# A change to a kernel

A Trainium2 kernel in raw Bass. Each change is traced through the code before it is run; then its result is given, and at the end why.

## The inputs

From the reference program:

~~~python
D_MODEL = 1024
BATCH = 1
SEQ = 512
DEPTH = 1
DEC_BATCH = 1
DEC_SEQ = 1024
PAST_LEN = 128
HEAD_DIM = 64
HQ_A = 8
HKV_A = 2
H_B = 8
D_MIX = (HQ_A + H_B) * HEAD_DIM
SPLITS = (HQ_A * HEAD_DIM,
          HQ_A * HEAD_DIM + HKV_A * HEAD_DIM,
          HQ_A * HEAD_DIM + 2 * HKV_A * HEAD_DIM,
          HQ_A * HEAD_DIM + 2 * HKV_A * HEAD_DIM + H_B * HEAD_DIM,
          HQ_A * HEAD_DIM + 2 * HKV_A * HEAD_DIM + 2 * H_B * HEAD_DIM)
D_IN = HQ_A * HEAD_DIM + 2 * HKV_A * HEAD_DIM + 3 * H_B * HEAD_DIM
WINDOW = 128
BLK = 128
ROPE_THETA = 500000.0
ROT_DIM = HEAD_DIM // 4
GRID_W = 64
NA_ROWS = 8
NA_COLS = 16
NA_QROWS = 2
N_COLBLK = GRID_W // NA_COLS
KEY_COLS = 2 * NA_COLS
N_EXPERTS = 16
CAP_FACTOR = 2
D_EXPERT = 2 * D_MODEL
RMS_EPS = 1e-6
NEG_INF = -1e30
kernel_name = "hymba_window_natten_ec_moe_encoder"
_drawn_inputs = setup_inputs
def setup_inputs(seed: int = 0) -> dict:
    key = jax.random.key(seed)
    ks = jax.random.split(key, 16)
    f32 = jnp.float32
    nrm = lambda k, shape, s: jax.random.normal(k, shape, f32) * s
    return {
        "x_prompt": nrm(ks[0], (BATCH, SEQ, D_MODEL), 1.0),
        "x_sample": nrm(ks[1], (DEC_BATCH, DEC_SEQ, D_MODEL), 1.0),
        "g_attn": 1.0 + nrm(ks[2], (DEPTH, D_MODEL), 0.01),
        "w_in": nrm(ks[3], (DEPTH, D_MODEL, D_IN), D_MODEL ** -0.5),
        "g_out_a": 1.0 + nrm(ks[4], (DEPTH, HQ_A * HEAD_DIM), 0.01),
        "g_out_b": 1.0 + nrm(ks[5], (DEPTH, H_B * HEAD_DIM), 0.01),
        "sink_a": nrm(ks[6], (DEPTH, HQ_A), 0.5),
        "rpb_b": nrm(ks[7], (DEPTH, H_B, 2 * NA_ROWS - 1, 2 * NA_COLS - 1), 0.1),
        "w_out": nrm(ks[8], (DEPTH, D_MIX, D_MODEL), D_MIX ** -0.5),
        "g_ffn": 1.0 + nrm(ks[9], (DEPTH, D_MODEL), 0.01),
        "w_router": nrm(ks[10], (DEPTH, D_MODEL, N_EXPERTS), D_MODEL ** -0.5),
        "w_gate": nrm(ks[11], (DEPTH, N_EXPERTS, D_MODEL, D_EXPERT), D_MODEL ** -0.5),
        "w_up": nrm(ks[12], (DEPTH, N_EXPERTS, D_MODEL, D_EXPERT), D_MODEL ** -0.5),
        "w_down": nrm(ks[13], (DEPTH, N_EXPERTS, D_EXPERT, D_MODEL), D_EXPERT ** -0.5),
        "g_final": 1.0 + nrm(ks[14], (D_MODEL,), 0.01),
    }
def setup_inputs(seed=0):
    import zlib
    import numpy as np
    out = dict(_drawn_inputs(seed))
    spreads = {}
    factors = {'g_attn': 3.62,
     'g_out_a': 7.271,
     'g_out_b': 17.638,
     'sink_a': 64.0,
     'g_ffn': 6.211,
     'g_final': 32.886}
    for name, (base, spread) in spreads.items():
        noise = np.random.default_rng([zlib.crc32(name.encode()), seed]).standard_normal(out[name].shape)
        drawn = base * np.exp(spread * noise) if base else spread * noise
        out[name] = __import__('jax').numpy.asarray(drawn.astype(out[name].dtype))
    for name, factor in factors.items():
        out[name] = (out[name] * factor).astype(out[name].dtype)
    return out
~~~

## The kernel

This version passes the check below. Parts that the changes do not touch are left out, as marked.

~~~python
import numpy as np
from contextlib import ExitStack
import concourse.bass as bass
from concourse import mybir
F32 = mybir.dt.float32
F32R = mybir.dt.float32r
BF16 = mybir.dt.bfloat16
U32 = mybir.dt.uint32
ACT = mybir.ActivationFunctionType
ALU = mybir.AluOpType
AX = mybir.AxisListType
P = 128
D = 1024
DT = D // P
S_TOK, P_TOK = 1024, 512
TOK = S_TOK + P_TOK
TILES = TOK // P
S_TILES = S_TOK // P
GROUP = 512
G_TILES = GROUP // P
GROUPS = TOK // GROUP
HD = 64
ROT_HALF = 8
GRID_W = 64
KEY_ROWS = 8
QA, KA, QB, KB = 4, 1, 4, 4
V_CHUNKS = 5
# ... lines 28 to 34 stand in the diff
EXPERTS = 16
DF = 2048
FT = DF // P
# ... lines 38 to 46 stand in the diff
def buffers(nc, ctx):
    def sb(name, shape, dt=F32):
        return ctx.enter_context(nc.sbuf_tensor(name, shape, dt))
    def ps(name, shape, dt=F32):
        return ctx.enter_context(nc.psum_tensor(name, shape, dt))
    def sem(name):
        return ctx.enter_context(nc.semaphore(name))
    return sb, ps, sem
def three_pass(nc, out, stationary, moving, first, last):
    (sh, sl), (mh, ml) = stationary, moving
    nc.tensor.matmul(out, sh, mh, start=first, stop=False)
    nc.tensor.matmul(out, sh, ml, start=False, stop=False)
    return nc.tensor.matmul(out, sl, mh, start=False, stop=last)
START = 1
REFINE = 6
def inverse_root(dve, step, done, ss, rt, tmp, out, scale):
    mean, sq, corr = tmp
    dve.reciprocal(out, rt).then_inc(step, 1)
    dve.tensor_scalar(mean, ss, scale, EPS, ALU.mult, ALU.add).then_inc(step, 1)
    dve.wait_ge(step, done + 2)
    dve.tensor_tensor(sq, out, out, ALU.mult).then_inc(step, 1)
    dve.wait_ge(step, done + 3)
    dve.tensor_tensor(corr, sq, mean, ALU.mult).then_inc(step, 1)
    dve.wait_ge(step, done + 4)
    dve.tensor_scalar(sq, corr, -0.5, 1.5, ALU.mult, ALU.add).then_inc(step, 1)
# ... lines 72 to 77 stand in the diff
        sb, ps, sem = buffers(nc, ctx)
        X_SLOTS, W_SLOTS, AHEAD = 2, 3, 2
        x = sb("pj_x", [P, X_SLOTS, D])
        xn = sb("pj_xn", [P, D])
# ... lines 82 to 95 stand in the diff
        cos = sb("pj_cos", [P, GROUP])
# ... lines 97 to 103 stand in the diff
        w_in = [sem(f"pj_w_in{i}") for i in range(W_SLOTS)]
        table_in = sem("pj_table_in")
        squared = sem("pj_squared")
        root = sem("pj_root")
        refined = sem("pj_refined")
        normed = sem("pj_normed")
        transposed = sem("pj_transposed")
        hi_x = sem("pj_hi_x")
        lo_x = sem("pj_lo_x")
        hi_w = sem("pj_hi_w")
# ... lines 114 to 298 stand in the diff
KEY_COL = [0, 8, 24, 32]
BIAS_STRIPS = [0, 1, 3]
NEAR_KEYS = 12 * K_COLS
V_ROWS = P // K_COLS
NEAR_ROWS = [(0, 0, 12), (8, 4, 12), (0, 0, 8)]
GRID_H = [16, 16, 8]
V_TILES = [(0, V_ROWS * i) for i in range(4)] + [(S_TOK, V_ROWS * i) for i in range(2)]
class Window:
    def __init__(self, tile, first_key, keys, mask_at):
        self.window = True
        self.tile, self.first_key, self.keys, self.mask_at = tile, first_key, keys, mask_at
class Near:
    def __init__(self, number, kind, strip):
        self.window = False
        self.number, self.kind, self.strip = number, kind, strip
        self.group = 0 if kind < 2 else S_TOK
# ... lines 315 to 323 stand in the diff
        for b in range(tiles):
            lo, hi = max(b - 1, 0), min(b + 1, tiles - 1)
            window.append(Window(first + b, first + lo, (hi - lo + 1) * P, (lo - b + 1) * P))
    near = [Near(3 * strip + kind, kind, strip) for strip in range(STRIPS) for kind in range(3)]
    lead = 2
    turns = [b for pair in zip(window[lead:], near) for b in pair]
    return window[:lead] + turns + near[len(window) - lead:]
def attend(nc, d, keep):
    ctx = ExitStack()
    with ctx:
        sb, ps, sem = buffers(nc, ctx)
        blocks = attention_blocks()
        units = [(b, pair, bi) for bi, b in enumerate(blocks) for pair in range(PAIRS)]
        N = len(units)
        window_units = [sum(x[0].window for x in units[:u]) for u in range(N)]
        near_start = {b.number: PAIRS * bi for bi, b in enumerate(blocks) if not b.window}
        PROBS, STATS, FLIPS, OUTS, BIASES, V_SLOTS = 6, 4, 6, 2, 3, 2 * len(V_TILES)
# ... lines 341 to 344 left out
        bias = sb("at_bias", [P, BIASES, 2 * PAIRS, NEAR_KEYS])
# ... lines 346 to 349 left out
        ident = sb("at_ident", [P, P])
# ... lines 351 to 359 left out
        out_ps = [ps(f"at_out{i}", [P, 512]) for i in range(OUTS)]
        v_ps = [ps(f"at_v{i}", [P, 512]) for i in range(2)]
        const_in = sem("at_const_in")
# ... lines 363 to 376 left out
        v_turned = sem("at_v_turned")
        v_copied = sem("at_v_copied")
# ... lines 379 to 383 left out
        def _(sp):
            def load_bias(n):
                b = blocks[near_start[n] // PAIRS]
                slot, strip = n % BIASES, BIAS_STRIPS.index(1 if b.strip == 2 else b.strip)
                sp.dma_start(bias[:, slot, :, 0:b.keys],
                             d["near_bias"][b.kind, strip][:, :, 0:b.keys]).then_inc(bias_in[slot], 16)
                sp.dma_start(mask[:, slot, 0:b.keys],
                             d["near_mask"][b.kind, b.strip][:, 0:b.keys]).then_inc(bias_in[slot], 16)
            sp.dma_start(ident[:], d["ident"]).then_inc(const_in, 16)
            sp.dma_start(band[:], d["band"]).then_inc(const_in, 16)
            sp.dma_start(sink[:], d["sink"]).then_inc(const_in, 16)
            for n in range(BIASES):
                load_bias(n)
            for bi, b in enumerate(blocks):
# ... lines 398 to 400 left out
                else:
                    rows = d["o_grid"][(b.group // GRID_W) + b.q_row:(b.group // GRID_W) + b.q_row + Q_ROWS,
                                       b.strip * Q_COLS:(b.strip + 1) * Q_COLS, 512:1024]
                    sp.dma_start(rows, o[:, bi % 2, :]).then_inc(stored[bi % 2], 16)
# ... lines 405 to 409 left out
        def _(pool):
            def mask_bias(n):
                slot, keys = n % BIASES, blocks[near_start[n] // PAIRS].keys
                pool.wait_ge(bias_in[slot], 32 * (n // BIASES + 1))
                pool.tensor_tensor(bias[:, slot, :, 0:keys], bias[:, slot, :, 0:keys],
                                   mask[:, slot, 0:keys].unsqueeze(1).broadcast_to([P, 2 * PAIRS, keys]),
                                   ALU.add).then_inc(masked, 1)
            def stage_v(n):
                strip, i = divmod(n, len(V_TILES))
                t0 = V_TILES[i][0] + V_TILES[i][1] * GRID_W
# ... lines 420 to 426 stand in the diff
            for u in range(N):
                for n in step_of:
                    if u == (step_of[n - 2] + 1 if n >= 2 else 0):
                        stage_v(n)
                for n in near_start:
                    if u == (near_start[n - BIASES] + PAIRS + 2 if n >= BIASES else len(V_TILES)):
# ... lines 433 to 438 left out
        def _(act):
            for u in range(N + 1):
                if u < N:
                    b, r = units[u][0], u % STATS
                    act.wait_ge(bounded, u + 1)
                    for h in range(2):
                        p = probs[:, (2 * u + h) % PROBS, 0:b.keys]
                        act.activation(p, p, ACT.Exp, bias=neg_top[:, r, h:h + 1],
                                       accum_out=sums[:, r, h:h + 1]).then_inc(exped, 1)
# ... lines 448 to 464 left out
        def _(dve):
# ... lines 466 to 468 left out
            for u in range(N + 2):
# ... lines 470 to 497 left out
                if 1 <= u < N + 1:
# ... lines 499 to 512 left out
                    dve.tensor_copy(flipped[:, (2 * v + 1) % FLIPS, 0:keys],
                                    flip_ps[1][:, 0:keys]).then_inc(copied[1], 1)
                if u >= 2:
# ... lines 516 to 521 left out
                    if b.window:
                        dst = o[:, bi % 2, :].rearrange("p (h c e) -> p h c e", h=2, c=PAIRS)[:, :, pair, :]
                    else:
                        dst = o[:, bi % 2, pair * P:(pair + 1) * P].rearrange("p (h e) -> p h e", h=2)
                    own = out_ps[v % OUTS][:, 0:2 * (P + HD)].rearrange("p (h x) -> p h x", h=2)[:, :, 0:HD]
                    dve.tensor_tensor(dst, own,
                                      rden[:, r, :].unsqueeze(2).broadcast_to([P, 2, HD]),
                                      ALU.mult).then_inc(scaled, 1)
        @block.tensor
        def _(pe):
            pe.wait_ge(const_in, 48)
            for u in range(N + 2):
                if u < N:
                    b, pair, bi = units[u]
                    for h in range(2):
                        if u >= 1:
# ... lines 538 to 550 stand in the diff
                    for h in range(2):
                        pe.wait_ge(exped, 2 * v + h + 1)
                        if v >= 1:
                            pe.wait_ge(copied[h], v)
                        for c in range(0, units[v][0].keys, P):
                            last = nc.tensor.transpose(flip_ps[h][:, c:c + P],
                                                       probs[:, (2 * v + h) % PROBS, c:c + P], ident[:])
                        last.then_inc(flipped_ps, 1)
                if u >= 2:
                    v = u - 2
                    b, pair, bi = units[v]
                    if not b.window and pair == 0:
                        pe.wait_ge(v_copied, len(V_TILES) * (b.strip + 1))
                    if v >= OUTS:
                        pe.wait_ge(scaled, v - OUTS + 1)
                    for h in range(2):
                        pe.wait_ge(copied[h], v + 1)
# ... lines 568 to 574 stand in the diff
                            last = nc.tensor.matmul(out_ps[v % OUTS][:, h * P:(h + 1) * P],
                                                    flipped[:, (2 * v + h) % FLIPS, i * P:(i + 1) * P],
                                                    values, start=i == 0, stop=i == tiles - 1)
                    last.then_inc(weighed, 1)
                if u in v_step:
                    n = v_step[u]
                    if n >= 2:
                        pe.wait_ge(v_copied, n - 1)
                    pe.wait_ge(v_staged, PAIRS * (n + 1))
                    for c in range(PAIRS):
                        last = nc.tensor.transpose(v_ps[n % 2][:, c * P:(c + 1) * P], v_stage[:, n % 2, c, :],
                                                   ident[:])
                    last.then_inc(v_turned, 1)
EARLY_ROUNDS = {TILES - 2: 2, TILES - 1: 3, TILES: 2}
def take_best(dve, route, steps, done, prompt, r):
    found, placed, dropped = steps
    first, width = (PROMPT_AT, P_TOK) if prompt else (0, S_TOK)
    part, c = slice(first, first + EXPERTS), slice(8 * r, 8 * r + 8)
    rows, other = (route.rows[part, i, 0:width] for i in (r % 2, 1 - r % 2))
    if done:
        dve.wait_ge(dropped, done)
    dve.max(route.best[part, c], rows).then_inc(found, 1)
    dve.wait_ge(found, done + 1)
    dve.max_index(route.at[part, c], route.best[part, c], rows).then_inc(placed, 1)
    dve.match_replace(other, route.best[part, c], rows, -2.0).then_inc(dropped, 1)
def mix(nc, d, route):
    ctx = ExitStack()
    with ctx:
        sb, ps, sem = buffers(nc, ctx)
        HALF = D // 2
        w = sb("mx_w", [P, DT, D])
        w_hi = sb("mx_w_hi", [P, DT, D], F32R)
        w_lo = sb("mx_w_lo", [P, DT, D], F32R)
# ... lines 608 to 610 left out
        ident = sb("mx_ident", [P, P])
        eps = sb("mx_eps", [P, 1])
# ... lines 613 to 620 left out
        junk = sb("mx_junk", [P, D], BF16)
        ss1, rt1, rs1 = (sb(f"mx_{n}1", [P, 2]) for n in ("ss", "rt", "rs"))
        ss2, rt2, rs2 = (sb(f"mx_{n}2", [P, 1]) for n in ("ss", "rt", "rs"))
# ... lines 624 to 626 left out
        bank = [ps(f"mx_ps{i}", [P, 512]) for i in range(8)]
        const_in = sem("mx_const_in")
        late_in = sem("mx_late_in")
        w_in = [sem(f"mx_w_in{i}") for i in range(DT)]
        ready = sem("mx_ready")
        o_in = [sem(f"mx_o_in{i}") for i in range(2)]
        x_in = [sem(f"mx_x_in{i}") for i in range(2)]
        hi_w, lo_w = sem("mx_hi_w"), sem("mx_lo_w")
        squared = sem("mx_squared")
        root1, root2 = sem("mx_root1"), sem("mx_root2")
        refined = sem("mx_refined")
# ... lines 638 to 878 left out
    def __init__(self, sem, at_f, bank):
        self.steps = [sem(f"ch_{n}") for n in ("found", "placed", "dropped")]
        self.floated, self.turned, self.done = sem("ch_floated"), sem("ch_turned"), sem("ch_done")
        self.at_f, self.bank = at_f, bank
    READY = 6
def choose(dve, route, ch):
    early = sum(EARLY_ROUNDS.values())
# ... lines 886 to 892 left out
    at, best = ch.bank
# ... lines 894 to 902 left out
    at, best = ch.bank
# ... lines 904 to 907 left out
WIDE = 512
# ... lines 909 to 911 left out
W_COLS = ROWS4 * WIDE
UP_CHUNKS = 4 * QUARTERS
W_CHUNKS = UP_CHUNKS + HALVES * FT // ROWS4
def experts(nc, d, route):
    ctx = ExitStack()
    with ctx:
        sb, ps, sem = buffers(nc, ctx)
        SLOTS, AHEAD = 4, 3
        w = sb("ex_w", [P, SLOTS, W_COLS])
        w_hi = sb("ex_w_hi", [P, SLOTS, W_COLS], F32R)
        w_lo = sb("ex_w_lo", [P, SLOTS, W_COLS], F32R)
        ident = sb("ex_ident", [P, P])
# ... lines 924 to 952 left out
        turn_ps = [ps(f"ex_turn_ps{i}", [P, WIDE]) for i in range(2)]
        y_ps = [down_ps, up_ps]
        ch = Choice(sem, sb("ch_at_f", [ROWS, S_CAP]), [down_ps[0], down_ps[1]])
        const_in = sem("ex_const_in")
        w_in = [sem(f"ex_w_in{i}") for i in range(SLOTS)]
        hi_w = sem("ex_hi_w")
        lo_w = sem("ex_lo_w")
        chunk_done = sem("ex_chunk_done")
# ... lines 961 to 965 left out
        x_turned, hi_x, lo_x = sem("ex_x_turned"), sem("ex_hi_x"), sem("ex_lo_x")
# ... lines 967 to 1040 left out
            def split(n0, c):
                act.wait_ge(w_in[c % SLOTS], n0 * (16 // SLOTS) + 16 * (c // SLOTS + 1))
                act.activation(w_hi[:, c % SLOTS, :], w[:, c % SLOTS, :], ACT.Copy).then_inc(hi_w, 1)
# ... lines 1044 to 1092 left out
            def split(n0, c):
                dve.wait_ge(hi_w, n0 + c + 1)
                dve.tensor_tensor(w_lo[:, c % SLOTS, :], w[:, c % SLOTS, :], w_hi[:, c % SLOTS, :].bitcast(F32),
                                  ALU.subtract).then_inc(lo_w, 1)
# ... lines 1097 to 1223 left out
def finish(nc, d):
    ctx = ExitStack()
    with ctx:
        sb, ps, sem = buffers(nc, ctx)
        gain = sb("fi_gain", [P, D])
        eps = sb("fi_eps", [P, 1])
        x = sb("fi_x", [P, TILES, D])
        junk = sb("fi_junk", [P, D], BF16)
        ss, rt, rs = (sb(f"fi_{n}", [P, TILES]) for n in ("ss", "rt", "rs"))
        tmp = sb("fi_tmp", [P, 3])
        const_in, eps_set = sem("fi_const_in"), sem("fi_eps_set")
        x_in = [sem(f"fi_x_in{t}") for t in range(TILES)]
        stored = sem("fi_stored")
        squared, root, refined, normed = sem("fi_squared"), sem("fi_root"), sem("fi_refined"), sem("fi_normed")
# ... lines 1238 to 1249 left out
        def _(pool):
            pool.memset(eps[:], EPS).then_inc(eps_set, 1)
        @block.scalar
        def _(act):
            act.wait_ge(eps_set, 1)
            for t in range(TILES):
                act.wait_ge(x_in[t], 16)
                act.wait_ge(squared, t)
                act.activation(junk[:], x[:, t, :], ACT.Square, accum_out=ss[:, t:t + 1]).then_inc(squared, 1)
                act.wait_ge(squared, t + 1)
                act.activation(rt[:, t:t + 1], ss[:, t:t + 1], ACT.Sqrt, bias=eps[:],
                               scale=1.0 / D).then_inc(root, 1)
        @block.vector
        def _(dve):
            dve.wait_ge(const_in, 16)
            for t in range(TILES):
                dve.wait_ge(root, t + 1)
                inverse_root(dve, refined, t * REFINE, ss[:, t:t + 1], rt[:, t:t + 1],
                             [tmp[:, i:i + 1] for i in range(3)], rs[:, t:t + 1], 1.0 / D)
                dve.scalar_tensor_tensor(out=x[:, t, :], in0=x[:, t, :], scalar=rs[:, t:t + 1],
                                         in1=gain[:], op0=ALU.mult, op1=ALU.mult).then_inc(normed, 1)
def program(nc, d):
    d["o"] = nc.dram_tensor("o_scratch", [TILES, P, D], F32, kind="Internal").ap()
    d["o_grid"] = d["o"].rearrange("t (r c) e -> (t r) c e", c=GRID_W)
    d["h"] = nc.dram_tensor("h_scratch", [TOK, D], F32, kind="Internal").ap()
    d["acc"] = nc.dram_tensor("acc_scratch", [TOK, D], F32, kind="Internal").ap()
    d["x_tiles"] = d["x"].rearrange("g t p e -> (g t) p e")
    d["h_tiles"] = d["h"].rearrange("(t p) e -> t p e", p=P)
    d["acc_tiles"] = d["acc"].rearrange("(t p) e -> t p e", p=P)
# ... lines 1279 to 1290 stand in the diff
        sb, _, _ = buffers(nc, outer)
        route = Route(
            rows=sb("rows", [PROMPT_AT + EXPERTS, 2, S_TOK]),
            best=sb("best", [PROMPT_AT + EXPERTS, S_CAP]),
            at=sb("best_at", [PROMPT_AT + EXPERTS, S_CAP], U32),
            gates=sb("gates", [P, 2, EXPERTS]),
            index=sb("index", [P, 2, EXPERTS + 1], U32),
# ... lines 1298 to 1301 left out
def columns():
# ... lines 1303 to 1308 left out
    out += [span(va0)] + [span(vb0 + P * c) for c in range(V_CHUNKS - 1)]
    return np.array(out)
def near_positions(kind, strip):
    q0, k0, _ = NEAR_ROWS[kind]
    q, k = np.arange(P)[:, None], np.arange(NEAR_KEYS)[None, :]
    return q0 + q // Q_COLS, Q_COLS * strip + q % Q_COLS, k0 + k // K_COLS, KEY_COL[strip] + k % K_COLS
def constants():
    c = {}
    inv = np.float32(500000.0) ** (-(np.arange(ROT_HALF, dtype=np.float32) * np.float32(2.0))
                                   / np.float32(2 * ROT_HALF))
# ... lines 1319 to 1337 stand in the diff
    for kind in range(len(NEAR_ROWS)):
        rows = GRID_H[kind]
        for strip in range(STRIPS):
            qr, qc, kr, kc = near_positions(kind, strip)
            rs, cs = np.clip(qr - 4, 0, rows - KEY_ROWS), np.clip(qc - 8, 0, GRID_W - 16)
            ok = (kr >= rs) & (kr < rs + KEY_ROWS) & (kc >= cs) & (kc < cs + 16)
            masks.append(np.where(ok, 0.0, NEG).astype(np.float32))
    c["near_mask"] = np.stack(masks).reshape(len(NEAR_ROWS), STRIPS, P, NEAR_KEYS)
    c["ident"] = np.eye(P, dtype=np.float32)
    return c
def layouts(i):
# ... lines 1349 to 1353 left out
    bias = []
    for kind in range(len(NEAR_ROWS)):
        for strip in BIAS_STRIPS:
# ... lines 1357 to 1391 left out
~~~

## The check

Each version is built for the chip and then run in the instruction-level simulator with its race detector on. The run must end, and the outputs must be finite and agree with the reference within bounds. A version can fail by a data race, a semaphore race, a deadlock, NaN or inf, wrong values, a read of memory that it has not written, or a refusal by the build. The simulator fills memory that was never written with NaN and refuses most reads of bytes that still belong to an earlier tile.

## Change 1, to the kernel above

~~~diff
--- before.py
+++ after.py
@@ -28,7 +28,7 @@
 ROTATED = QA + KA
 CHUNKS = QA + KA + QB + KB + V_CHUNKS
 FIRST_V = CHUNKS - V_CHUNKS
-AGAIN = [*range(ROTATED), FIRST_V]
+TURN = [p + ROT_HALF if p < ROT_HALF else p - ROT_HALF if p < 2 * ROT_HALF else p for p in range(32)]
 EPS = 1e-6
 SCALE = float(HD) ** -0.5
 NEG = -1e30
@@ -38,9 +38,24 @@
 S_CAP, P_CAP = 2 * S_TOK // EXPERTS, 2 * P_TOK // EXPERTS
 CAP = S_CAP + P_CAP
 PROMPT_AT = 32
+class Tokens:
+    def __init__(self, sample, prompt):
+        self.sample, self.prompt = sample, prompt
+    def at(self, rows, chunk, first, n):
+        if first < S_TOK:
+            return self.sample[rows, chunk, first:first + n]
+        return self.prompt[rows, chunk, first - S_TOK:first - S_TOK + n]
+class Values:
+    def __init__(self, sample, prompt):
+        self.sample, self.prompt = sample, prompt
+    def tiles(self, first, n):
+        if first < S_TILES:
+            return self.sample[:, first:first + n, :]
+        return self.prompt[:, first - S_TILES:first - S_TILES + n, :]
 class Heads:
-    def __init__(self, q, k, v, vt):
+    def __init__(self, q, k, v, vt, x1_hi, x1_lo):
         self.q, self.k, self.v, self.vt = q, k, v, vt
+        self.x1_hi, self.x1_lo = x1_hi, x1_lo
 class Route:
     def __init__(self, rows, best, at, gates, index):
         self.rows, self.best, self.at, self.gates, self.index = rows, best, at, gates, index
@@ -72,6 +87,7 @@
     dve.wait_ge(step, done + 5)
     dve.tensor_tensor(out, out, sq, ALU.mult).then_inc(step, 1)
     dve.wait_ge(step, done + 6)
+FIRST_PREP = [1 + 4 * t for t in range(G_TILES)]
 def project(nc, d, keep):
     ctx = ExitStack()
     with ctx:
@@ -82,14 +98,14 @@
         junk = sb("pj_junk", [P, D], BF16)
         gain = sb("pj_gain", [P, D])
         eps = sb("pj_eps", [P, 1])
-        ss = sb("pj_ss", [P, G_TILES])
-        rt = sb("pj_rt", [P, G_TILES])
-        rs = sb("pj_rs", [P, G_TILES])
+        ss = sb("pj_ss", [P, TILES])
+        rt = sb("pj_rt", [P, TILES])
+        rs = sb("pj_rs", [P, TILES])
         tmp = sb("pj_tmp", [P, 3])
         ident = sb("pj_ident", [P, P])
-        rot = sb("pj_rot", [P, P])
-        x_hi = sb("pj_x_hi", [P, DT, GROUP], F32R)
-        x_lo = sb("pj_x_lo", [P, DT, GROUP], F32R)
+        x0_hi = sb("pj_x0_hi", [P, DT, GROUP], F32R)
+        x0_lo = sb("pj_x0_lo", [P, DT, GROUP], F32R)
+        x_hi, x_lo = [x0_hi, keep.x1_hi, x0_hi], [x0_lo, keep.x1_lo, x0_lo]
         w = sb("pj_w", [P, W_SLOTS, D])
         w_hi = sb("pj_w_hi", [P, W_SLOTS, DT, P], F32R)
         w_lo = sb("pj_w_lo", [P, W_SLOTS, DT, P], F32R)
@@ -97,7 +113,9 @@
         sin = sb("pj_sin", [P, GROUP])
         raw = sb("pj_raw", [P, 2, GROUP])
         turned = sb("pj_turned", [P, GROUP])
-        bank = [ps(f"pj_ps{i}", [P, 512]) for i in range(8)]
+        turn_ps = [ps(f"pj_turn{i}", [P, 512]) for i in range(4)]
+        out_ps = [ps(f"pj_out{i}", [P, 512]) for i in range(2)]
+        v_ps = ps("pj_v", [P, 512])
         const_in = sem("pj_const_in")
         eps_set = sem("pj_eps_set")
         x_in = [sem(f"pj_x_in{i}") for i in range(X_SLOTS)]
@@ -114,185 +132,218 @@
         lo_w = sem("pj_lo_w")
         chunk_done = sem("pj_chunk_done")
         taken = sem("pj_taken")
-        swapped = sem("pj_swapped")
+        shuffled = sem("pj_shuffled")
         rotated = sem("pj_rotated")
         again_done = sem("pj_again_done")
+        v_turned = sem("pj_v_turned")
+        v_copied = sem("pj_v_copied")
         block = ctx.enter_context(nc.Block())
+        N = GROUPS * CHUNKS
+        def next_tile(i, after):
+            g, n = divmod(i, CHUNKS)
+            if g + 1 < GROUPS and n - after in FIRST_PREP:
+                return (g + 1) * G_TILES + FIRST_PREP.index(n - after)
+            return None
         @block.sync
         def _(sp):
-            for dst, src in ((gain, d["g_attn"]), (ident, d["ident"]), (rot, d["rot"])):
-                sp.dma_start(dst[:], src).then_inc(const_in, 16)
-            with sp.Fori(0, GROUPS) as g:
-                for t in range(X_SLOTS):
-                    sp.wait_ge(normed, g * G_TILES + t + 1)
-                    sp.dma_start(x[:, t % X_SLOTS, :], d["x"][g, t]).then_inc(x_in[t % X_SLOTS], 16)
-                for n in range(W_SLOTS):
-                    sp.wait_ge(lo_w, g * CHUNKS + n + 1)
-                    sp.dma_start(w[:, n % W_SLOTS, :], d["w_in"][n]).then_inc(w_in[n % W_SLOTS], 16)
-                for t in range(X_SLOTS, G_TILES):
-                    sp.wait_ge(normed, g * G_TILES + t + 1)
-                    sp.dma_start(x[:, t % X_SLOTS, :], d["x"][g, t]).then_inc(x_in[t % X_SLOTS], 16)
-                sp.wait_ge(again_done, g * len(AGAIN) + 2)
+            def load_x(t):
+                if t >= X_SLOTS:
+                    sp.wait_ge(normed, t - X_SLOTS + 1)
+                sp.dma_start(x[:, t % X_SLOTS, :], d["x"][t // G_TILES, t % G_TILES]).then_inc(x_in[t % X_SLOTS], 16)
+            def load_w(i):
+                if i >= W_SLOTS:
+                    sp.wait_ge(lo_w, i - W_SLOTS + 1)
+                sp.dma_start(w[:, i % W_SLOTS, :], d["w_in"][i % CHUNKS]).then_inc(w_in[i % W_SLOTS], 16)
+            def load_tables(g):
+                if g:
+                    sp.wait_ge(again_done, g * ROTATED)
                 sp.dma_start(cos[:], d["cos"][g]).then_inc(table_in, 16)
                 sp.dma_start(sin[:], d["sin"][g]).then_inc(table_in, 16)
-                for n in range(W_SLOTS, CHUNKS):
-                    sp.wait_ge(lo_w, g * CHUNKS + n + 1)
-                    sp.dma_start(w[:, n % W_SLOTS, :], d["w_in"][n]).then_inc(w_in[n % W_SLOTS], 16)
+            load_x(0)
+            sp.dma_start(gain[:], d["g_attn"]).then_inc(const_in, 16)
+            sp.dma_start(ident[:], d["ident"]).then_inc(const_in, 16)
+            load_x(1)
+            load_w(0)
+            load_w(1)
+            load_x(2)
+            load_w(2)
+            load_x(3)
+            load_tables(0)
+            for i in range(N):
+                g, n = divmod(i, CHUNKS)
+                if i + W_SLOTS < N:
+                    load_w(i + W_SLOTS)
+                if next_tile(i, -1) is not None:
+                    load_x(next_tile(i, -1))
+                if n == ROTATED + 3 and g + 1 < GROUPS:
+                    load_tables(g + 1)
         @block.gpsimd
         def _(pool):
             pool.memset(eps[:], EPS).then_inc(eps_set, 1)
         @block.scalar
         def _(act):
+            def split(i):
+                act.wait_ge(w_in[i % W_SLOTS], 16 * (i // W_SLOTS + 1))
+                if i >= W_SLOTS:
+                    act.wait_ge(chunk_done, i - W_SLOTS + 1)
+                act.activation(w_hi[:, i % W_SLOTS, :, :].rearrange("p j c -> p (j c)"),
+                               w[:, i % W_SLOTS, :], ACT.Copy).then_inc(hi_w, 1)
+            def measure(t):
+                act.wait_ge(x_in[t % X_SLOTS], 16 * (t // X_SLOTS + 1))
+                if t:
+                    act.wait_ge(squared, t)
+                act.activation(junk[:], x[:, t % X_SLOTS, :], ACT.Square,
+                               accum_out=ss[:, t:t + 1]).then_inc(squared, 1)
+                act.wait_ge(squared, t + 1)
+                act.activation(rt[:, t:t + 1], ss[:, t:t + 1], ACT.Sqrt, bias=eps[:, 0:1],
+                               scale=1.0 / D).then_inc(root, 1)
+            def high(t):
+                g, c = t // G_TILES, t % G_TILES * P
+                for h in range(2):
+                    act.wait_ge(transposed, 2 * t + h + 1)
+                    act.activation(x_hi[g][:, 4 * h:4 * h + 4, c:c + P],
+                                   turn_ps[2 * (t % 2) + h][:].rearrange("p (j c) -> p j c", j=4),
+                                   ACT.Copy).then_inc(hi_x, 1)
             act.wait_ge(eps_set, 1)
-            act.sem_inc(taken, 2)
-            act.sem_inc(squared, START)
-            with act.Fori(0, GROUPS) as g:
-                def split(n):
-                    act.wait_ge(w_in[n % W_SLOTS], g * (16 * CHUNKS // W_SLOTS) + 16 * (n // W_SLOTS + 1))
-                    act.activation(w_hi[:, n % W_SLOTS, :, :].rearrange("p j c -> p (j c)"),
-                                   w[:, n % W_SLOTS, :], ACT.Copy).then_inc(hi_w, 1)
-                for t in range(G_TILES):
-                    act.wait_ge(x_in[t % X_SLOTS], g * (16 * G_TILES // X_SLOTS) + 16 * (t // X_SLOTS + 1))
-                    act.wait_ge(squared, g * G_TILES + t + START)
-                    act.activation(junk[:], x[:, t % X_SLOTS, :], ACT.Square,
-                                   accum_out=ss[:, t:t + 1]).then_inc(squared, 1)
-                    act.wait_ge(squared, g * G_TILES + t + 1 + START)
-                    act.activation(rt[:, t:t + 1], ss[:, t:t + 1], ACT.Sqrt, bias=eps[:, 0:1],
-                                   scale=1.0 / D).then_inc(root, 1)
-                    if t == 1:
-                        split(0)
-                    if t == 2:
-                        split(1)
-                for t in range(G_TILES):
-                    for h in range(2):
-                        act.wait_ge(transposed, g * (2 * G_TILES) + 2 * t + h + 1 + START)
-                        act.activation(x_hi[:, 4 * h:4 * h + 4, t * P:(t + 1) * P],
-                                       bank[2 * (t % 2) + h][:].rearrange("p (j c) -> p j c", j=4),
-                                       ACT.Copy).then_inc(hi_x, 1)
-                for n in range(CHUNKS + 1):
-                    if n > 0:
-                        act.wait_ge(chunk_done, g * CHUNKS + n)
-                    if n + AHEAD < CHUNKS and n + AHEAD >= 2:
-                        split(n + AHEAD)
-                    if n == 0:
-                        continue
-                    q = n - 1
-                    src = bank[4 + q % 2][:]
-                    if q in AGAIN:
-                        m = AGAIN.index(q)
-                        act.wait_ge(again_done, g * len(AGAIN) + m + 1)
-                        act.activation(raw[:, m % 2, :], src, ACT.Copy,
+            measure(0)
+            measure(1)
+            split(0)
+            measure(2)
+            high(0)
+            split(1)
+            measure(3)
+            for t in range(1, G_TILES):
+                high(t)
+            for i in range(N + 1):
+                if 0 < i:
+                    act.wait_ge(chunk_done, i)
+                    g, q = divmod(i - 1, CHUNKS)
+                    src, t0 = out_ps[(i - 1) % 2][:], g * GROUP
+                    if q < ROTATED or q == FIRST_V:
+                        slot = (q if q < ROTATED else ROTATED) % 2
+                        if q < ROTATED and g * ROTATED + q >= 2:
+                            act.wait_ge(again_done, g * ROTATED + q - 1)
+                        elif q == FIRST_V:
+                            act.wait_ge(again_done, (g + 1) * ROTATED)
+                        act.activation(raw[:, slot, :], src, ACT.Copy,
                                        scale=SCALE if q < QA else 1.0).then_inc(taken, 1)
                     elif q < ROTATED + QB:
-                        dst = keep.q[:, QA + q - ROTATED, bass.ds(g * GROUP, GROUP)]
+                        dst = keep.q.at(slice(0, P), QA + q - ROTATED, t0, GROUP)
                         act.activation(dst.rearrange("p (s r c) -> p r s c", s=STRIPS, r=Q_ROWS),
                                        src.rearrange("p (r s c) -> p r s c", s=STRIPS, r=Q_ROWS),
                                        ACT.Copy, scale=SCALE).then_inc(taken, 1)
                     elif q < FIRST_V:
-                        act.activation(keep.k[:, KA + q - ROTATED - QB, bass.ds(g * GROUP, GROUP)], src,
+                        act.activation(keep.k.at(slice(0, P), KA + q - ROTATED - QB, t0, GROUP), src,
                                        ACT.Copy).then_inc(taken, 1)
                     else:
-                        act.activation(keep.vt[:, q - FIRST_V - 1, bass.ds(g * GROUP, GROUP)], src,
+                        act.activation(keep.vt.at(slice(0, P), q - FIRST_V - 1, t0, GROUP), src,
                                        ACT.Copy).then_inc(taken, 1)
+                if i + AHEAD < N:
+                    split(i + AHEAD)
+                if next_tile(i, 0) is not None:
+                    measure(next_tile(i, 0))
+                if next_tile(i, 3) is not None:
+                    high(next_tile(i, 3))
         @block.vector
         def _(dve):
-            dve.wait_ge(const_in, 48)
-            dve.sem_inc(normed, X_SLOTS)
-            dve.sem_inc(lo_w, W_SLOTS)
-            dve.sem_inc(again_done, 2)
-            dve.sem_inc(transposed, START)
-            with dve.Fori(0, GROUPS) as g:
-                def split(n):
-                    dve.wait_ge(hi_w, g * CHUNKS + n + 1)
-                    dve.tensor_tensor(w_lo[:, n % W_SLOTS, :, :].rearrange("p j c -> p (j c)"),
-                                      w[:, n % W_SLOTS, :],
-                                      w_hi[:, n % W_SLOTS, :, :].rearrange("p j c -> p (j c)").bitcast(F32),
-                                      ALU.subtract).then_inc(lo_w, 1)
-                def norm(t):
-                    dve.wait_ge(root, g * G_TILES + t + 1)
-                    inverse_root(dve, refined, (g * G_TILES + t) * REFINE, ss[:, t:t + 1], rt[:, t:t + 1],
-                                 [tmp[:, i:i + 1] for i in range(3)], rs[:, t:t + 1], 1.0 / D)
-                    dve.wait_ge(transposed, g * (2 * G_TILES) + 2 * t + START)
-                    dve.scalar_tensor_tensor(out=xn[:], in0=x[:, t % X_SLOTS, :], scalar=rs[:, t:t + 1],
-                                             in1=gain[:], op0=ALU.mult, op1=ALU.mult).then_inc(normed, 1)
-                def low(t):
-                    for h in range(2):
-                        dve.wait_ge(hi_x, g * (2 * G_TILES) + 2 * t + h + 1)
-                        dst = x_lo[:, 4 * h:4 * h + 4, t * P:(t + 1) * P]
-                        dve.tensor_tensor(dst, bank[2 * (t % 2) + h][:].rearrange("p (j c) -> p j c", j=4),
-                                          x_hi[:, 4 * h:4 * h + 4, t * P:(t + 1) * P].bitcast(F32),
-                                          ALU.subtract).then_inc(lo_x, 1)
-                norm(0)
-                norm(1)
-                split(0)
-                norm(2)
-                low(0)
-                split(1)
-                norm(3)
-                for t in range(1, G_TILES):
-                    low(t)
-                for n in range(CHUNKS + 2):
-                    if n + AHEAD < CHUNKS:
-                        split(n + AHEAD)
-                    q = n - 2
-                    if q not in AGAIN:
-                        continue
-                    m = AGAIN.index(q)
-                    again = bank[6 + m % 2][:]
+            def split(i):
+                dve.wait_ge(hi_w, i + 1)
+                dve.tensor_tensor(w_lo[:, i % W_SLOTS, :, :].rearrange("p j c -> p (j c)"),
+                                  w[:, i % W_SLOTS, :],
+                                  w_hi[:, i % W_SLOTS, :, :].rearrange("p j c -> p (j c)").bitcast(F32),
+                                  ALU.subtract).then_inc(lo_w, 1)
+            def norm(t):
+                dve.wait_ge(root, t + 1)
+                inverse_root(dve, refined, t * REFINE, ss[:, t:t + 1], rt[:, t:t + 1],
+                             [tmp[:, i:i + 1] for i in range(3)], rs[:, t:t + 1], 1.0 / D)
+                if t:
+                    dve.wait_ge(transposed, 2 * t)
+                dve.scalar_tensor_tensor(out=xn[:], in0=x[:, t % X_SLOTS, :], scalar=rs[:, t:t + 1],
+                                         in1=gain[:], op0=ALU.mult, op1=ALU.mult).then_inc(normed, 1)
+            def low(t):
+                g, c = t // G_TILES, t % G_TILES * P
+                for h in range(2):
+                    dve.wait_ge(hi_x, 2 * t + h + 1)
+                    dve.tensor_tensor(x_lo[g][:, 4 * h:4 * h + 4, c:c + P],
+                                      turn_ps[2 * (t % 2) + h][:].rearrange("p (j c) -> p j c", j=4),
+                                      x_hi[g][:, 4 * h:4 * h + 4, c:c + P].bitcast(F32),
+                                      ALU.subtract).then_inc(lo_x, 1)
+            dve.wait_ge(const_in, 32)
+            norm(0)
+            norm(1)
+            split(0)
+            norm(2)
+            low(0)
+            split(1)
+            norm(3)
+            for t in range(1, G_TILES):
+                low(t)
+            for i in range(N + 2):
+                if i + AHEAD < N:
+                    split(i + AHEAD)
+                g, q = divmod(i - 1, CHUNKS)
+                if i > 0 and q < ROTATED and g < GROUPS:
+                    r = g * ROTATED + q
+                    mine = raw[:, q % 2, :]
+                    dve.wait_ge(taken, i)
+                    dve.stream_shuffle(mine, turned[:], TURN).then_inc(shuffled, 1)
                     if q == 0:
                         dve.wait_ge(table_in, g * 32 + 32)
-                    dve.wait_ge(swapped, g * len(AGAIN) + m + 1)
-                    if q < ROTATED:
-                        dve.tensor_tensor(turned[:], again, sin[:], ALU.mult).then_inc(rotated, 1)
-                        dve.tensor_tensor(raw[:, m % 2, :], raw[:, m % 2, :], cos[:],
-                                          ALU.mult).then_inc(rotated, 1)
-                        dve.wait_ge(rotated, g * (2 * ROTATED) + 2 * q + 2)
-                        dst = (keep.q[:, q, bass.ds(g * GROUP, GROUP)] if q < QA
-                               else keep.k[:, 0, bass.ds(g * GROUP, GROUP)])
-                        dve.tensor_tensor(dst, raw[:, m % 2, :], turned[:], ALU.add).then_inc(again_done, 1)
-                        dve.wait_ge(again_done, g * len(AGAIN) + m + 3)
-                    else:
-                        dve.tensor_copy(keep.v[:, bass.ds(g * G_TILES, G_TILES), :],
-                                        again.rearrange("p (t c) -> p t c", t=G_TILES)).then_inc(again_done, 1)
+                    dve.wait_ge(shuffled, r + 1)
+                    dve.tensor_tensor(turned[:], turned[:], sin[:], ALU.mult).then_inc(rotated, 1)
+                    dve.tensor_tensor(mine, mine, cos[:], ALU.mult).then_inc(rotated, 1)
+                    dve.wait_ge(rotated, 2 * r + 2)
+                    dst = (keep.q.at(slice(0, P), q, g * GROUP, GROUP) if q < QA
+                           else keep.k.at(slice(0, P), 0, g * GROUP, GROUP))
+                    dve.tensor_tensor(dst, mine, turned[:], ALU.add).then_inc(again_done, 1)
+                    dve.wait_ge(again_done, r + 1)
+                g, q = divmod(i - 2, CHUNKS)
+                if q == FIRST_V and g < GROUPS:
+                    dve.wait_ge(v_turned, g + 1)
+                    dve.tensor_copy(keep.v.tiles(g * G_TILES, G_TILES), v_ps[:].rearrange("p (t c) -> p t c", t=G_TILES)).then_inc(v_copied, 1)
+                if next_tile(i, 1) is not None:
+                    norm(next_tile(i, 1))
+                if next_tile(i, 3) is not None:
+                    low(next_tile(i, 3))
         @block.tensor
         def _(pe):
-            pe.wait_ge(const_in, 48)
-            with pe.Fori(0, GROUPS) as g:
-                for t in range(G_TILES):
-                    pe.wait_ge(normed, g * G_TILES + t + 1 + X_SLOTS)
-                    for h in range(2):
-                        if t >= 2:
-                            pe.wait_ge(lo_x, g * (2 * G_TILES) + 2 * (t - 2) + h + 1)
-                        for j in range(4):
-                            c0 = (4 * h + j) * P
-                            last = nc.tensor.transpose(bank[2 * (t % 2) + h][:, j * P:(j + 1) * P],
-                                                       xn[:, c0:c0 + P], ident[:])
-                        last.then_inc(transposed, 1)
-                for n in range(CHUNKS + 1):
-                    if n < CHUNKS:
-                        pe.wait_ge(lo_w, g * CHUNKS + n + 1 + W_SLOTS)
-                        pe.wait_ge(taken, g * CHUNKS + n + 1)
-                        if n == 0:
-                            pe.wait_ge(lo_x, (g + 1) * (2 * G_TILES))
-                        s = n % W_SLOTS
-                        for j in range(DT):
-                            last = three_pass(nc, bank[4 + n % 2][:], (w_hi[:, s, j, :], w_lo[:, s, j, :]),
-                                              (x_hi[:, j, :], x_lo[:, j, :]), j == 0, j == DT - 1)
-                        last.then_inc(chunk_done, 1)
-                    q = n - 1
-                    if q not in AGAIN:
-                        continue
-                    m = AGAIN.index(q)
-                    pe.wait_ge(taken, g * CHUNKS + q + 3)
-                    pe.wait_ge(again_done, g * len(AGAIN) + m + 1)
-                    if q < ROTATED:
-                        last = nc.tensor.matmul(bank[6 + m % 2][:], rot[:], raw[:, m % 2, :], start=True,
-                                                stop=True)
-                    else:
-                        for t in range(G_TILES):
-                            c = slice(t * P, (t + 1) * P)
-                            last = nc.tensor.transpose(bank[6 + m % 2][:, c], raw[:, m % 2, c], ident[:])
-                    last.then_inc(swapped, 1)
+            def turn(t):
+                pe.wait_ge(normed, t + 1)
+                for h in range(2):
+                    if t >= 2:
+                        pe.wait_ge(lo_x, 2 * (t - 2) + h + 1)
+                    for j in range(4):
+                        c0 = (4 * h + j) * P
+                        last = nc.tensor.transpose(turn_ps[2 * (t % 2) + h][:, j * P:(j + 1) * P],
+                                                   xn[:, c0:c0 + P], ident[:])
+                    last.then_inc(transposed, 1)
+            pe.wait_ge(const_in, 32)
+            for t in range(G_TILES):
+                turn(t)
+            for i in range(N + 1):
+                g, n = divmod(i, CHUNKS)
+                if i < N:
+                    pe.wait_ge(lo_w, i + 1)
+                    if i >= 2:
+                        pe.wait_ge(taken, i - 1)
+                    if n == 0:
+                        pe.wait_ge(lo_x, (g + 1) * (2 * G_TILES))
+                    s = i % W_SLOTS
+                    for j in range(DT):
+                        last = three_pass(nc, out_ps[i % 2][:], (w_hi[:, s, j, :], w_lo[:, s, j, :]),
+                                          (x_hi[g][:, j, :], x_lo[g][:, j, :]), j == 0, j == DT - 1)
+                    last.then_inc(chunk_done, 1)
+                g, q = divmod(i - 1, CHUNKS)
+                if q == FIRST_V:
+                    pe.wait_ge(taken, i)
+                    if g:
+                        pe.wait_ge(v_copied, g)
+                    for t in range(G_TILES):
+                        c = slice(t * P, (t + 1) * P)
+                        last = nc.tensor.transpose(v_ps[:, c], raw[:, ROTATED % 2, c], ident[:])
+                    last.then_inc(v_turned, 1)
+                if next_tile(i, 2) is not None:
+                    turn(next_tile(i, 2))
 WINDOW_KEYS = 3 * P
 PAIRS = 4
 STRIPS, Q_ROWS, Q_COLS, K_COLS = 4, 8, 16, 32
@@ -315,9 +366,6 @@
         self.q_row, self.k_row, rows = NEAR_ROWS[kind]
         self.keys = rows * K_COLS
         self.v_tiles = [V_TILES.index((self.group, self.k_row + V_ROWS * i)) for i in range(self.keys // P)]
-    def grid(self, x, row, rows, col, cols):
-        t0 = self.group + row * GRID_W
-        return x[:, t0:t0 + rows * GRID_W].rearrange("p (r c) -> p r c", c=GRID_W)[:, :, col:col + cols]
 def attention_blocks():
     window = []
     for first, tiles in ((0, S_TILES), (S_TILES, TILES - S_TILES)):
@@ -420,7 +468,7 @@
                 if n >= 2:
                     pool.wait_ge(v_turned, n - 1)
                 for c in range(PAIRS):
-                    src = keep.vt[:, c, t0:t0 + V_ROWS * GRID_W].rearrange("p (r c) -> p r c", c=GRID_W)
+                    src = keep.vt.at(slice(0, P), c, t0, V_ROWS * GRID_W).rearrange("p (r c) -> p r c", c=GRID_W)
                     pool.tensor_copy(v_stage[:, n % 2, c, :].rearrange("p (r c) -> p r c", c=K_COLS),
                                      src[:, :, KEY_COL[strip]:KEY_COL[strip] + K_COLS]).then_inc(v_staged, 1)
             step_of = {n: u for u, n in v_step.items()}
@@ -538,13 +586,13 @@
                             pe.wait_ge(added, 2 * (u - 1) + h + 1)
                         rows = slice(h * HD, (h + 1) * HD)
                         if b.window:
-                            q = keep.q[rows, pair, b.tile * P:(b.tile + 1) * P]
-                            k = keep.k[rows, 0, b.first_key * P:b.first_key * P + b.keys]
+                            q = keep.q.at(rows, pair, b.tile * P, P)
+                            k = keep.k.at(rows, 0, b.first_key * P, b.keys)
                         else:
                             q0 = b.kind * GROUP + b.strip * P
-                            q = keep.q[rows, QA + pair, q0:q0 + P]
-                            k = b.grid(keep.k[rows, KA + pair, :], b.k_row, b.keys // K_COLS,
-                                       KEY_COL[b.strip], K_COLS)
+                            q = keep.q.at(rows, QA + pair, q0, P)
+                            k_rows = keep.k.at(rows, KA + pair, b.group + b.k_row * GRID_W, b.keys // K_COLS * GRID_W)
+                            k = k_rows.rearrange("p (r c) -> p r c", c=GRID_W)[:, :, KEY_COL[b.strip]:KEY_COL[b.strip] + K_COLS]
                         nc.tensor.matmul(score[h][:, 0:b.keys], q, k, start=True, stop=True).then_inc(scored, 1)
                 if 1 <= u < N + 1:
                     v = u - 1
@@ -568,7 +616,7 @@
                         tiles = b.keys // P
                         for i in range(tiles):
                             if b.window:
-                                values = keep.v[:, b.first_key + i, :]
+                                values = keep.v.tiles(b.first_key + i, 1)[:, 0, :]
                             else:
                                 slot = (len(V_TILES) * b.strip + b.v_tiles[i]) % V_SLOTS
                                 values = v_near[:, slot, pair * P:(pair + 1) * P]
@@ -1279,12 +1327,15 @@
     d["out_tiles"] = d["out"].rearrange("(t p) e -> t p e", p=P)
     with ExitStack() as outer:
         sb, _, _ = buffers(nc, outer)
-        keep = Heads(
-            q=sb("q", [P, QA + QB, TOK]),
-            k=sb("k", [P, KA + KB, TOK]),
-            v=sb("v", [P, TILES, P]),
-            vt=sb("vt", [P, V_CHUNKS - 1, TOK]),
-        )
+        q_s, k_s = sb("q_s", [P, QA + QB, S_TOK]), sb("k_s", [P, KA + KB, S_TOK])
+        v_s, vt_s = sb("v_s", [P, S_TILES, P]), sb("vt_s", [P, V_CHUNKS - 1, S_TOK])
+        with ExitStack() as early:
+            early_sb, _, _ = buffers(nc, early)
+            x1_hi = early_sb("x1_hi", [P, DT, GROUP], F32R)
+            x1_lo = early_sb("x1_lo", [P, DT, GROUP], F32R)
+        q_p, k_p = sb("q_p", [P, QA + QB, P_TOK]), sb("k_p", [P, KA + KB, P_TOK])
+        v_p, vt_p = sb("v_p", [P, TILES - S_TILES, P]), sb("vt_p", [P, V_CHUNKS - 1, P_TOK])
+        keep = Heads(Tokens(q_s, q_p), Tokens(k_s, k_p), Values(v_s, v_p), Tokens(vt_s, vt_p), x1_hi, x1_lo)
         project(nc, d, keep)
         attend(nc, d, keep)
     with ExitStack() as outer:
@@ -1319,19 +1370,13 @@
     ang = (np.arange(S_TOK, dtype=np.float32)[:, None] * inv[None, :]).astype(np.float32)
     cos = np.ones((P, S_TOK), np.float32)
     sin = np.zeros((P, S_TOK), np.float32)
-    rot = np.zeros((P, P), np.float32)
     for p in range(P):
         dd = p % HD
         if dd < 2 * ROT_HALF:
             cos[p] = np.cos(ang[:, dd % ROT_HALF])
-            sin[p] = np.sin(ang[:, dd % ROT_HALF])
-            if dd < ROT_HALF:
-                rot[p + ROT_HALF, p] = -1.0
-            else:
-                rot[p - ROT_HALF, p] = 1.0
+            sin[p] = np.sin(ang[:, dd % ROT_HALF]) * (-1.0 if dd < ROT_HALF else 1.0)
     c["cos"] = np.stack([cos[:, 0:512], cos[:, 512:1024], cos[:, 0:512]])
     c["sin"] = np.stack([sin[:, 0:512], sin[:, 512:1024], sin[:, 0:512]])
-    c["rot"] = rot
     i, j = np.arange(P)[:, None], np.arange(3 * P)[None, :]
     c["band"] = np.where(np.abs(j - P - i) <= P, 0.0, NEG).astype(np.float32)
     masks = []
~~~

### Trace

1. Hunks in order.
- `AGAIN` goes; `TURN` is a 32-entry permutation.
- Classes `Tokens` and `Values` are new; `Heads` gains `x1_hi`, `x1_lo`.
- `FIRST_PREP` = [1, 5, 9, 13].
- `ss`, `rt`, `rs` widen to 12 columns; `rot` goes; `x_hi`, `x_lo` become the lists [x0, x1, x0].
- PSUM becomes `turn_ps` (4), `out_ps` (2), `v_ps` (1).
- `swapped` becomes `shuffled`; `v_turned`, `v_copied` are added. All four loops unroll over N = 54 chunks (CHUNKS 18, ROTATED 5, FIRST_V 13), the `sem_inc` preloads go, and `stream_shuffle` replaces the `rot` matmul.
- `grid` goes; `attend` reads through `.at` and `.tiles`.
- `program` splits the kept tensors and frees `x1_hi`, `x1_lo` before allocating `q_p`, `k_p`, `v_p`, `vt_p`.
- `sin` takes the sign.

2. Loads. `const_in` gets two DMAs and both waits are 32. `load_x(4)` issues at i = 0, behind `normed` 3, which is norm(2), the slot's last reader; measure(2) precedes it through `root`. Further loads come at i = 4, 8, 12 and 18 to 30. `load_w(i)` waits `lo_w` i−2, the split of chunk i−3, so one DMA is in flight per slot semaphore. `load_tables(1)` at i = 8 waits `again_done` 5, after every group 0 read of `cos` and `sin`; the VectorE waits on `table_in` are 32, 64, 96. Each buffer is free when refilled.

3. Weights. The ScalarE `split(i)` waits `chunk_done` i−2, the chunk that read the slot. The VectorE `split(i)` follows it through `hi_w` i+1, which also protects `w_lo`. TensorE waits `lo_w` i+1 and `taken` i−1, the copy out of the same `out_ps` bank. Without the preloads these counts match.

4. Cycles? For tile 4, measure runs at ScalarE step 1, norm at VectorE step 2, turn at TensorE step 3, high and low at step 4. TensorE step 3 needs `lo_w` 4 (VectorE step 1) and `normed` 5. Before norm(4), VectorE step 2 needs `taken` 2 (ScalarE step 2, chunk 1) and `hi_w` 5 (ScalarE step 2, `chunk_done` 2). ScalarE step 4 needs `chunk_done` 4 and `transposed` 9, both from TensorE step 3. Chunk 4 needs `lo_w` 5 from VectorE step 2. VectorE step 4 needs `taken` 4, issued before high(4). norm(5) at step 6 waits `transposed` 10 from step 3. The last tile, 11, has low at step 34, so `lo_x` is 24 before chunk 36 asks for it. Every wait points backwards.

5. `turn_ps`. turn(t) waits `lo_x` 2(t−2)+h+1, which implies high of that bank. low(t, h) follows high(t, h) through `hi_x`, and h+1 is a different bank. No two engines meet on one bank.

6. `x0` reuse. high(8) writes `x0_hi` at ScalarE step 22, after `chunk_done` 22; chunk 17 was its last TensorE reader. low(0..3) also read it: high(8) waits `transposed` 17, and turn(8) waits `lo_x` 13. low(8) follows `hi_x` 17. Group 0 is finished with both halves.

7. Aliasing. `x1_hi` and `x1_lo` are [128, 8, 512] of 4 bytes, 16 KiB each. The prompt tensors are 16 (`q_p`), 10, 2 and 8 KiB, allocated after `with ExitStack() as early` closes, so they may cover the same 32 KiB. Is any x1 read later than a prompt write? TensorE reads x1 in chunks 18 to 35, and VectorE reads `x1_hi` in low(4..7). The first prompt write is VectorE step 37, after `taken` 37, which follows `chunk_done` 37; the lows are behind `lo_x` 16 at chunk 18. ScalarE writes `q_p` from step 42, and `v_p` is written behind `v_turned` 3. Each name is written before it is read: x1 by high and low of tiles 4 to 7, the prompt tensors wholly in group 2. Whether the builder accepts a released handle is not shown, and the Trainium skill does not say.

8. Space. Kept tensors stay at 72 + 36 = 108 KiB provided the freed bytes are reused; `x0` equals the old `x_hi`, `x_lo`, and `rot` frees 512 bytes. Lines 1291 onward and the allocator are not printed, so no sum is formed.

9. `raw` slots for rotated chunks. Slot q%2 is rewritten after `again_done` g·5+q−1. At g = 0, q = 2 that is 1, the add of q = 0. At g = 1, q = 0 the wait is 4, but slot 0 was last read by r = 4, needing 5. ScalarE already waited `again_done` 5 at `q == FIRST_V` of group 0, which covers it.

10. `raw` slot 1 after the V chunk. TensorE reads `raw[:, 1]` at step 14, and only `v_turned` marks completion. ScalarE rewrites slot 1 at step 20 (g = 1, q = 1) with no wait on `v_turned`. It does wait `chunk_done` 20, incremented by chunk 19's last matmul, issued after those transposes. The Trainium skill, "TensorE: Matmul & The Clock Gate", states that matmuls start and end in program order and that a transpose is a matmul. A second chain exists: VectorE waits `v_turned` 1 at step 15, before the add at step 19 that raises `again_done` to 6, though ScalarE waits only 5 here. VectorE split(18) at step 16 does come after that wait, and chunk 18 needs its `lo_w` 19, so `chunk_done` 20 carries the order by semaphores. Group 2 repeats this at steps 32, 33, 34 and 38.

11. `v_ps`. TensorE waits `taken` i (14 at step 14, the copy of chunk 13) and `v_copied` g; VectorE waits `v_turned` g+1. At i = 0, divmod(−2, 18) gives q = 16 and divmod(−1, 18) gives 17, so neither V branch fires early.

12. VectorE neighbours. The shuffle writes `turned` after `again_done` r, the previous add. `shuffled` r+1 precedes both multiplies, including the in-place write of `mine`. `rotated` 2r+2 precedes the add. All operands are in SBUF and start at partition 0. norm waits `transposed` 2t before rewriting `xn`.

13. Rotation values. The old matmul gave out[p] = −raw[p+8] for dd < 8 and +raw[p−8] for 8 ≤ dd < 16. `TURN` swaps 0..7 with 8..15 and is its own inverse, so direction does not matter; the sign now sits in `sin`. Applied per 32 partitions it also swaps 32..47 and 96..111, where dd ≥ 32 and `sin` is 0 against finite data. The argument order of `stream_shuffle(mine, turned[:], TURN)` decides the step: every other VectorE call printed puts the output first, as in `dve.tensor_copy(dest, src)`. Output first would read `turned` at step 1 before any write to it. The signature is not printed, and the waits around the call fit `mine` as source.

14. `attend`. Window keys stay inside one part: tile 7 ends at 1024, tile 8 starts at prompt offset 0. Near kind 1 reads 256 to 1024 (12 rows), kind 2 reads 1024 to 1536, and q0 = 1024 + strip·128 falls in the prompt part. `stage_v` spans 256 tokens from 0..768, 1024 and 1280. `keep.v.tiles(8, 1)` maps to `v_p[:, 0:1]`. Nothing crosses the split.

15. Weighing. The printed waits order every reused buffer, and no cycle appears. Two points remain open on unseen behaviour: the operand order in step 13, which would give an unwritten read of `turned`, and the released handles in step 7. The riskiest new access is the first write of `q_p` over x1's bytes, closed by `dve.wait_ge(taken, i)` at i = 37. The forecast is a pass, with moderate confidence.

Verdict before the run: it passes the check (chance of passing: 62 in 100).

### Result

The version read memory that it had not written, or went out of bounds.

~~~text
RuntimeError: Attempt to read data for sbuf tensor pj_turned (id: 34) accessed memory that's uninitialized
~~~

## Trying a fix

Step 13 found this fault. The message's `pj_turned` is its `turned`, id 34, unwritten when the first `stream_shuffle` reads it, so the output comes first. The repair must supply `turned` as output and `mine` as source; clearing `turned` beforehand would only lose `mine`.

~~~diff
--- before.py
+++ after.py
@@ -287,5 +287,5 @@
                     mine = raw[:, q % 2, :]
                     dve.wait_ge(taken, i)
-                    dve.stream_shuffle(mine, turned[:], TURN).then_inc(shuffled, 1)
+                    dve.stream_shuffle(turned[:], mine, TURN).then_inc(shuffled, 1)
                     if q == 0:
                         dve.wait_ge(table_in, g * 32 + 32)
~~~

With the operands exchanged, the shuffle reads `mine` behind `taken` and fills `turned` before the multiply by `sin` behind `shuffled`. No count and no space changes, and `TURN` is its own inverse. What remains is a fault the early stop hid: the prompt tensors over the released bytes of `x1_hi` and `x1_lo`, or the reads in `attend`. The traced waits cover those, so a pass is likely. Chance of passing: 86 in 100.

The patched version passed the check.

The run confirms the operand order: the read is gone and the outputs agree with the reference; the patched version was not run on a chip. The patch cures the fault, adds no wait and gives up no part of the change. Only one `stream_shuffle` is printed, so no other place needs mending. The reuse of the `x1_hi` and `x1_lo` bytes passed with the whole version; no run tested that hunk alone.

## Why change 1 failed

Positional VectorE calls take the output first, as `dve.reciprocal(out, rt)` does. In the passing kernel the first access to `turned` was a write, `dve.tensor_tensor(turned[:], again, sin[:], ALU.mult)`, fed from PSUM.

By the code, a chip would be harmed too (not run): the shuffle would overwrite `raw` with stale bytes, so the 5 rotated chunks of each of the 3 groups would no longer come from the projection.

The trace in hindsight. Step 13 reached the line, then set the danger aside with "the waits around the call fit `mine` as source". The waits show what the author meant; they do not decide which argument is the output. The assumption was that `stream_shuffle` might break the order that the printed positional VectorE calls follow, such as `dve.match_replace(other, route.best[part, c], rows, -2.0)`. Nothing printed supported an exception.

Step 12 had already stated the wrong direction as fact, with "The shuffle writes `turned`": in the failing version it writes `mine`. Step 15 listed the point as "unseen behaviour", named the write of `q_p` as the riskiest access and forecast a pass; the convention made an unwritten read the likelier outcome.

Step 8 has a slip: 72 + 36 = 108 KiB recounts correctly from `program`, but "Lines 1291 onward" are partly printed. The other open point, the released `x1_hi` and `x1_lo`, stands in the patched version and did not fail the check.

To carry over. When a change adds an instruction with positional operands, read it output first as the neighbouring calls do, and check who wrote the operand that then becomes the source. Waits around the call show intent and do not settle operand order.
